# A change to a kernel

A Trainium2 kernel in Tile for eight cores. Each change is traced through the code before it is run; then its result is given, and at the end why.

## The inputs

From the reference program:

~~~python
D_MODEL = 1024
BATCH = 1
SEQ = 1024
DEPTH = 2
GRID_W = 64
CTX_LEN = 256
N_MIXERS = 2
HEAD_DIM = 64
NORM_EPS = 1e-6
ATTN_SCALE = HEAD_DIM ** -0.5
A_HEADS = 16
A_KV_HEADS = 4
A_GROUP = A_HEADS // A_KV_HEADS
A_WIDTH = A_HEADS * HEAD_DIM
A_KV_WIDTH = A_KV_HEADS * HEAD_DIM
A_IN = 2 * A_WIDTH + 2 * A_KV_WIDTH
ROPE_THETA = 10000.0
ROPE_AXIS_DIM = HEAD_DIM // 2
ROPE_HALF = ROPE_AXIS_DIM // 2
Q_BLOCK = 128
B_HEADS = 16
B_WIDTH = B_HEADS * HEAD_DIM
B_IN = 4 * B_WIDTH
WIN_R = 8
WIN_C = 16
N_A_LAYERS = (DEPTH + N_MIXERS - 1) // N_MIXERS
N_B_LAYERS = DEPTH // N_MIXERS
kernel_name = "hybrid_gqa_natten_prefix_dit"
_drawn_inputs = setup_float32
def setup_float32(seed: int = 0) -> dict:
    key = jax.random.key(0)
    ks = jax.random.split(key, 20)
    f32 = jnp.float32
    d = D_MODEL
    nrm = lambda k, shp, s: (jax.random.normal(k, shp, f32) * s)
    return {
        "x": nrm(ks[0], (BATCH, SEQ, d), 1.0),
        "c": nrm(ks[1], (BATCH, d), 1.0),
        "ctx": nrm(ks[2], (BATCH, CTX_LEN, d), 1.0),
        "c_ctx": nrm(ks[3], (d,), 1.0),
        "norm_g": 1.0 + nrm(ks[4], (DEPTH, d), 0.02),
        "w_mod": nrm(ks[5], (DEPTH, d, 3 * d), 0.5 * d ** -0.5),
        "b_mod": nrm(ks[6], (DEPTH, 3 * d), 0.01),
        "a_w_in": nrm(ks[7], (N_A_LAYERS, d, A_IN), d ** -0.5),
        "a_q_norm_g": 1.0 + nrm(ks[8], (N_A_LAYERS, HEAD_DIM), 0.02),
        "a_k_norm_g": 1.0 + nrm(ks[9], (N_A_LAYERS, HEAD_DIM), 0.02),
        "a_w_out": nrm(ks[10], (N_A_LAYERS, A_WIDTH, d), A_WIDTH ** -0.5),
        "b_w_in": nrm(ks[11], (N_B_LAYERS, d, B_IN), d ** -0.5),
        "b_rpb": nrm(ks[12], (N_B_LAYERS, B_HEADS, 2 * WIN_R - 1, 2 * WIN_C - 1), 0.02),
        "b_w_out": nrm(ks[13], (N_B_LAYERS, B_WIDTH, d), B_WIDTH ** -0.5),
        "final_norm_g": 1.0 + nrm(ks[14], (d,), 0.02),
    }
def setup_float32(seed=0):
    import zlib
    import numpy as np
    out = dict(_drawn_inputs(seed))
    spreads = {}
    factors = {'ctx': 3.171,
     'norm_g': 8.0,
     'b_mod': 8.0,
     'a_q_norm_g': 8.0,
     'a_k_norm_g': 8.0,
     'b_rpb': 59.029,
     'final_norm_g': 8.337}
    for name, (base, spread) in spreads.items():
        noise = np.random.default_rng([zlib.crc32(name.encode()), seed]).standard_normal(out[name].shape)
        drawn = base * np.exp(spread * noise) if base else spread * noise
        out[name] = __import__('jax').numpy.asarray(drawn.astype(out[name].dtype))
    for name, factor in factors.items():
        out[name] = (out[name] * factor).astype(out[name].dtype)
    return out
def setup_inputs():
    return {k: jnp.asarray(v).astype(jnp.bfloat16) for k, v in setup_float32(0).items()}
~~~

## The kernel

This version passes the check below.

~~~python
import numpy as np
import ml_dtypes
from concourse import bass, mybir
F32 = mybir.dt.float32
F32R = mybir.dt.float32r
F16 = mybir.dt.float16
BF = mybir.dt.bfloat16
ACT = mybir.ActivationFunctionType
ALU = mybir.AluOpType
AX = mybir.AxisListType
G8 = [list(range(8))]
NEG = -30000.0
CORES = ("core_a", "core_b", "hbm")
def input_shard_spec():
    return {
        "x": (None, CORES, None),
        "ctx": (None, CORES, None),
        "w_mod": (None, None, CORES),
        "b_mod": (None, CORES),
        "b_rpb": (None, CORES, None, None),
    }
def _tables():
    p = np.arange(128)
    d = p % 64
    axis, half, i = d // 32, (d % 32) // 16, d % 16
    inv = (10000.0 ** (-np.arange(0, 32, 2, dtype=np.float32) / 32)).astype(np.float32)
    tok = np.arange(1024)
    pos = np.stack([tok // 64, tok % 64]).astype(np.float32)
    ang = pos[axis] * inv[i][:, None]
    cos, sin = np.cos(ang), np.sin(ang) * np.where(half == 0, -1.0, 1.0)[:, None]
    tab = np.zeros((8, 128, 2, 160), np.float32)
    for r in range(8):
        tab[r, :, 0, :128] = cos[:, 128 * r:128 * r + 128]
        tab[r, :, 0, 128:] = 1.0
        tab[r, :, 1, :128] = sin[:, 128 * r:128 * r + 128]
    ident = np.eye(128, dtype=np.float32)
    block = (p[:, None] // 64 == p[None, :] // 64).astype(np.float32)
    cf = np.concatenate([ident, block], 1)
    c = np.arange(64)
    c0 = np.clip(c - 8, 0, 48)
    ok = (c[None] >= c0[:, None]) & (c[None] < c0[:, None] + 16)
    ms = np.where(ok, 0.0, NEG)
    mt = ms.T
    ch = np.zeros((128, 832), np.float32)
    ch[:, 0:128] = ident
    ch[:, 128:192] = 1.0
    ch[:, 192:256] = np.concatenate([mt, mt])
    ch[:, 256:320] = np.concatenate([ms, ms])
    j = np.arange(31)[:, None]
    y = np.arange(256)[None]
    ch[0:31, 320:576] = (y - 48 - j) % 64 == 0
    ch[0:31, 576:832] = (78 - y - j) % 64 == 0
    cb = np.zeros((128, 192), np.float32)
    cb[:, 0:128] = ident
    for h in range(2):
        for dr in range(15):
            cb[h * 15 + dr, 128 + h * 15 + dr] = 1.0
            cb[h * 15 + dr, 160 + h * 15 + 14 - dr] = 1.0
    return tab, cf, ch.astype(np.float16), cb.astype(ml_dtypes.bfloat16)
LO = [0, 0, 0, 2, 4, 6, 8, 8]
NR = [8, 8, 9, 9, 9, 9, 8, 8]
UL = [(0, 4), (0, 4), (0, 5), (1, 6), (2, 7), (3, 8), (4, 8), (4, 8)]
def kernel(tc, ins, outs):
    nc = tc.nc
    out = outs[0]
    V, S, P, T = nc.vector, nc.scalar, nc.gpsimd, nc.tensor
    tab_np, cf_np, ch_np, cb_np = _tables()
    tab_d = nc.inline_tensor(tab_np, name="tabd")
    cf_d = nc.inline_tensor(cf_np, name="cfd")
    ch_d = nc.inline_tensor(ch_np, name="chd")
    cb_d = nc.inline_tensor(cb_np, name="cbd")
    pid = nc.sync.partition_id()
    with tc.sbuf_pool(name="w", bufs=1) as wp, tc.sbuf_pool(name="k", bufs=1) as kp, \
            tc.sbuf_pool(name="t", bufs=2) as tp, \
            tc.psum_pool(name="pa", bufs=2) as pa, tc.psum_pool(name="pb", bufs=4) as pb:
        def bank(shape, dt=F32, name="bk"):
            return pb.tile(shape, dt, name=name, tag="bk")
        def big(shape, dt=F32, name="bg"):
            return pa.tile(shape, dt, name=name, tag="bg")
        S.preload_act_table_set("natural_log_exp_and_others")
        dma = nc.sync.dma_start
        def after(d, ref):
            tc.add_manual_dep(d.ins, ref.ins.name, mybir.DependencyInfo(
                mybir.DependencyClass.Sync, mybir.DependencyReason.DATA), reason="queue order")
        xci = kp.tile([128, 2, 1024], BF, name="xci", tag="VC")
        xin, cin = xci[:, 0], xci[0:32, 1]
        vec = kp.tile([16, 128], BF, name="vec")
        vec2 = kp.tile([32, 128], BF, name="vec2")
        cb = kp.tile([128, 192], BF, name="cb")
        cf = kp.tile([128, 256], F32, name="cf")
        ch = kp.tile([128, 832], F16, name="ch")
        tab = kp.tile([128, 2, 160], F32, name="tab")
        wm = [wp.tile([128, 8, 384], BF, name="wm0", tag="wm")]
        wa = wp.tile([128, 8, 2560], BF, name="wa", tag="wa")
        wao = wp.tile([128, 8, 1024], BF, name="wao", tag="wao")
        gfb = wp.tile([128, 1024], BF, name="gfb")
        rp = kp.tile([30, 31], BF, name="rp")
        V.memset(vec2[:], 0.0)
        wmv = ins["w_mod"].rearrange("l (k p) c -> l p k c", p=128)
        wav = ins["a_w_in"][0].rearrange("(k p) c -> p k c", p=128)
        wbv = ins["b_w_in"][0].rearrange("(k p) c -> p k c", p=128)
        dma(out=cb[:], in_=cb_d[:, :])
        dma(out=vec[0:8, :], in_=ins["c"][0].rearrange("(a b) -> a b", b=128))
        dma(out=vec[8:16, :], in_=ins["c_ctx"][:].rearrange("(a b) -> a b", b=128))
        dma(out=cin, in_=ins["ctx"][0])
        dma(out=xin, in_=ins["x"][0])
        dma(out=wm[0][:], in_=wmv[0])
        dma(out=vec2[0:16, :], in_=ins["norm_g"][:, :].rearrange("l (a b) -> (l a) b", b=128))
        dma(out=vec2[16:22, :], in_=ins["b_mod"][:, :].rearrange("l (a b) -> (l a) b", b=128))
        for u, nm in enumerate(("a_q_norm_g", "a_k_norm_g")):
            dma(out=vec2[22 + u:23 + u, :].rearrange("o (v d) -> o v d", v=2),
                in_=ins[nm][:, :].unsqueeze(1).broadcast_to([1, 2, 64]))
        dma(out=rp[:], in_=ins["b_rpb"][0].rearrange("h a b -> (h a) b"))
        dma(out=ch[:], in_=ch_d[:, :])
        dma(out=cf[:], in_=cf_d[:, :])
        dma(out=wa[:, :, 1024:1280], in_=wav[:, :, 1024:1280])
        idb, idf, idh = cb[:, 0:128], cf[:, 0:128], ch[:, 0:128]
        ones64 = ch[:, 128:192]
        onr = kp.tile([128, 128], F32R, name="onr")
        blr = kp.tile([128, 128], F32R, name="blr")
        one_f = tp.tile([128, 128], F32, name="one_f", tag="lnv")
        V.memset(one_f[:], 1.0)
        V.tensor_copy(onr[:], one_f[:])
        V.tensor_copy(blr[:], cf[:, 128:256])
        epsc = kp.tile([128, 1], F32, name="epsc")
        V.memset(epsc[:], 1e-6)
        c44 = kp.tile([128, 1], F32, name="c44")
        V.memset(c44[:], 44.0)
        vps = bank([128, 16], BF, "vps")
        T.transpose(vps[:], vec[:], idb[0:16, 0:16])
        cT = kp.tile([128, 16], F32, name="cT")
        V.tensor_copy(cT[:], vps[:])
        sc = kp.tile([128, 4, 16], F32, name="sc")
        V.tensor_scalar_max(sc[:, 0], cT[:], -44.0)
        S.activation(sc[:, 1], sc[:, 0], ACT.Exp, scale=-1.0)
        S.activation(sc[:, 2], sc[:, 1], ACT.Ln, bias=1.0)
        S.activation(sc[:, 1], sc[:, 2], ACT.Exp, scale=-1.0)
        V.tensor_mul(sc[:, 3], sc[:, 1], cT[:])
        sl = kp.tile([128, 8, 4], F16, name="sl")
        slv = sc[:, 3].rearrange("p (v k) -> p k v", v=2)
        V.tensor_copy(sl[:, :, 0:2], slv)
        V.tensor_sub(sl[:, :, 2:4], slv, sl[:, :, 0:2])
        def matvec(l):
            ps = bank([128, 3, 4], name="mps")
            for s in range(3):
                for k in range(8):
                    T.matmul(ps[:, s, :], wm[l][:, k, 128 * s:128 * s + 128], sl[:, k, :],
                             start=(k == 0), stop=(k == 7))
            return ps
        def modloc(l, ps):
            loc = kp.tile([128, 3, 2], F32, name=f"mloc{l}")
            tmp = kp.tile([128, 3, 2], F32, name=f"mtmp{l}")
            V.tensor_copy(tmp[:], ps[:, :, 0:2])
            V.tensor_add(loc[:], tmp[:], ps[:, :, 2:4])
            V.tensor_add(loc[:], loc[:],
                         vt[:, 16 + 3 * l:19 + 3 * l].unsqueeze(2).broadcast_to([128, 3, 2]))
            al = kp.tile([128, 8, 3, 2], F32, name=f"mall{l}")
            return loc, al
        def modsend(cc, recv, loc, al):
            return cc.remote_dma_broadcast_einops(
                al[:].rearrange("p r s v -> p r (s v)"), loc[:].rearrange("p s v -> p (s v)"),
                remote_sem=recv, repeat="R p f -> S p R f")
        def modfin(l, al):
            m = al[:].rearrange("p r s v -> p (r s) v")
            a = kp.tile([128, 2, 8], F32, name=f"a{l}")
            sh = kp.tile([128, 2, 8], F32, name=f"sh{l}")
            gt = kp.tile([128, 2, 8], F32, name=f"gt{l}")
            gn = (g0T, g1T)[l]
            for v in range(2):
                ref = V.scalar_tensor_tensor(a[:, v], m[:, 8:16, v], 1.0, gn, ALU.add, ALU.mult)
                V.tensor_copy(sh[:, v], m[:, 0:8, v])
                V.tensor_copy(gt[:, v], m[:, 16:24, v])
            return a, sh, gt, ref
        xT = kp.tile([128, 8, 160], F32, name="xT", tag="xT")
        sq0 = tp.tile([128, 8, 160], F32R, name="sq0", tag="x5")
        xp = bank([128, 8, 128], BF, "xp")
        xc = bank([128, 8, 32], BF, "xc")
        for k in range(8):
            T.transpose(xc[:, k, :], cin[:, 128 * k:128 * k + 128], idb[0:32, 0:32])
        for k in range(8):
            T.transpose(xp[:, k, :], xin[:, 128 * k:128 * k + 128], idb)
        V.tensor_copy(xT[:, :, 128:160], xc[:])
        S.activation(sq0[:, :, 128:160], xc[:], ACT.Square)
        for k in (0, 4):
            V.tensor_copy(xT[:, k:k + 4, 0:128], xp[:, k:k + 4])
            S.activation(sq0[:, k:k + 4, 0:128], xp[:, k:k + 4], ACT.Square)
        def ssq_mm(ps, sq, k0, n):
            for k in range(k0, k0 + n):
                T.matmul(ps[:], onr[:], sq[:, k, :], start=(k == 0), stop=(k == 7))
        def rstd_from(ps, name):
            lnv = tp.tile([128, 160], F32, name="lnv", tag="lnv")
            rb = kp.tile([128, 160], F32, name=name)
            S.activation(lnv[:], ps[:], ACT.Ln, scale=1.0 / 1024, bias=epsc[:])
            S.activation(rb[:], lnv[:], ACT.Exp, scale=-0.5)
            return rb
        vps2 = bank([128, 32], BF, "vps2")
        T.transpose(vps2[:], vec2[:], idb[0:32, 0:32])
        vt = kp.tile([128, 32], F32, name="vt")
        V.tensor_copy(vt[:], vps2[:])
        g0T, g1T = vt[:, 0:8], vt[:, 8:16]
        mps0 = matvec(0)
        rps0 = bank([128, 160], name="rps")
        ssq_mm(rps0, sq0, 0, 8)
        warm = bank([128, 512], name="warm")
        for k in range(9):
            T.matmul(warm[:], idb, xin[:, 0:512], start=True, stop=True)
        loc0, al0 = modloc(0, mps0)
        with tc.collective(replica_groups=G8, shared_outs=[al0[:]], sems=1) as cc:
            (recv,) = cc.sems
            inc = modsend(cc, recv, loc0, al0)
            cc.wait_inc(recv, inc, acquire=[al0[:]])
        rb0 = rstd_from(rps0, "rb0")
        h32 = tp.tile([128, 8, 160], F32, name="xn", tag="x5")
        for k in (0, 4):
            V.tensor_mul(h32[:, k:k + 4], xT[:, k:k + 4], rb0[:].unsqueeze(1).broadcast_to([128, 4, 160]))
            if k == 0:
                a0, sh0, gt0, mod_ref = modfin(0, al0)
        KAB = kp.tile([128, 9216], F16, name="KAB", tag="KAB")
        KA = KAB[:, 0:5120].rearrange("p (r g t) -> p r g t", r=8, g=4)
        KB = KAB[:, 5120:9216].rearrange("p (r g t) -> p r g t", r=8, g=4)
        KC = kp.tile([128, 4, 256], F16, name="KC", tag="KC")
        QB = kp.tile([128, 8, 2, 160], F16, name="QB", tag="QB")
        KBC = kp.tile([128, 4, 256], F16, name="KBC")
        for t_, v_ in ((QB, 0.0), (KBC, 1.0), (KB, 1.0)):
            P.memset(t_[64:128], v_)
        wm.append(wp.tile([128, 8, 384], BF, name="wm1", tag="wm"))
        for d in (
                dma(out=tab[:], in_=tab_d[bass.ds(pid, 1)].rearrange("o p a b -> (o p) a b")),
                dma(out=wa[:, :, 1280:1536], in_=wav[:, :, 1280:1536]),
                dma(out=wm[1][:], in_=wmv[1]),
                dma(out=wa[:, :, 0:512], in_=wav[:, :, 0:512]),
                dma(out=wa[:, :, 512:1024], in_=wav[:, :, 512:1024])):
            after(d, mod_ref)
        hhi = kp.tile([128, 8, 160], F16, name="hhi", tag="hhi")
        hlo = kp.tile([128, 8, 160], F16, name="hlo", tag="hlo")
        hc_ = h32[:, :, 128:160]
        V.tensor_mul(hc_, hc_, a0[:, 1].unsqueeze(2).broadcast_to([128, 8, 32]))
        V.tensor_add(hc_, hc_, sh0[:, 1].unsqueeze(2).broadcast_to([128, 8, 32]))
        for k in range(8):
            S.activation(h32[:, k, 0:128], h32[:, k, 0:128], ACT.Identity, scale=a0[:, 0, k:k + 1],
                         bias=sh0[:, 0, k:k + 1])
            if k % 2:
                kk = slice(k - 1, k + 1)
                V.tensor_copy(hhi[:, kk], h32[:, kk])
                V.tensor_sub(hlo[:, kk], h32[:, kk], hhi[:, kk])
        SHUF = [(i + 16) % 32 for i in range(32)]
        gsc = kp.tile([128, 2, 2], F32, name="gsc")
        V.tensor_scalar_mul(gsc[:, 0, 0:1], vt[:, 22:23], 0.125)
        V.tensor_copy(gsc[:, 0, 1:2], vt[:, 23:24])
        V.stream_shuffle(gsc[:, 1], gsc[:, 0], SHUF)
        gtab = kp.tile([128, 2, 2, 160], F32, name="gtab")
        for u in (1, 0):
            for w_ in range(2):
                P.tensor_scalar_mul(gtab[:, u, w_], tab[:, w_], gsc[:, w_, u:u + 1])
        def qk_proj(cols, n, pool=bank):
            ps = pool([128, n, 160], name="qps")
            for k in range(8):
                for m in range(n):
                    w_ = wa[:, k, cols + 128 * m:cols + 128 * m + 128]
                    T.matmul(ps[:, m, :], w_, hhi[:, k], start=(k == 0 and m == 0), stop=False,
                             skip_group_check=True)
                    T.matmul(ps[:, m, :], w_, hlo[:, k], start=False, stop=(k == 7), skip_group_check=True)
            return ps
        class Tail:
            def __init__(self, ps, n, u):
                self.ps, self.n, self.u = ps, n, u
                self.qg = tp.tile([128, n, 160], F32, name="qg", tag="qg")
                self.rot = tp.tile([128, n, 160], F32, name="rot", tag="rot")
                self.rs = tp.tile([128, n, 160], F32, name="rs", tag="rs")
            def a(self):
                n, ps = self.n, self.ps
                sq = tp.tile([128, n, 160], F32R, name="qsq", tag="qsq")
                self.sq_ref = S.activation(sq[:], ps[:], ACT.Square)
                self.ss = bank([128, n, 160], name="ssps")
                T.matmul(self.ss[:], blr[:], sq[:], start=True, stop=True)
                V.stream_shuffle(self.rot[:], ps[:], SHUF)
                P.tensor_mul(self.rot[:], self.rot[:], gtab[:, self.u, 1].unsqueeze(1).broadcast_to([128, n, 160]))
                V.tensor_mul(self.qg[:], ps[:], gtab[:, self.u, 0].unsqueeze(1).broadcast_to([128, n, 160]))
            def b(self):
                S.activation(self.rs[:], self.ss[:], ACT.Ln, scale=1.0 / 64, bias=epsc[:])
                S.activation(self.rs[:], self.rs[:], ACT.Exp, scale=-0.5)
                V.tensor_add(self.qg[:], self.qg[:], self.rot[:])
                V.tensor_mul(self.qg[:], self.qg[:], self.rs[:])
        kps = qk_proj(1024, 2)
        vsb = kp.tile([128, 256], F16, name="vsb")
        vcs = kp.tile([32, 256], F16, name="vcs")
        vp = bank([128, 256], name="vp")
        for k in range(8):
            T.matmul(vp[:], hhi[:, k, 0:128], wa[:, k, 1280:1536], start=(k == 0), stop=(k == 7))
        S.copy(vsb[:], vp[:])
        ks = kp.tile([128, 2, 2, 160], F16, name="ks")
        khi = kp.tile([64, 2, 160], F16, name="khi")
        kt = Tail(kps, 2, 1)
        kt.a()
        kt.b()
        kg = kt.qg
        V.tensor_copy(khi[:], kg[0:64])
        S.copy(ks[64:128, :, 1], kg[64:128])
        S.copy(ks[64:128, :, 0], kg[0:64])
        V.tensor_sub(ks[0:64, :, 0], kg[0:64], khi[:])
        ks_ref = V.tensor_sub(ks[0:64, :, 1], kg[64:128], ks[64:128, :, 1])
        vp2 = bank([32, 256], name="vp2")
        for k in range(8):
            T.matmul(vp2[:], hhi[:, k, 128:160], wa[:, k, 1280:1536], start=(k == 0), stop=(k == 7))
        S.copy(vcs[:], vp2[:])
        VA = kp.tile([128, 8, 256], F16, name="VA", tag="VA")
        VC = kp.tile([32, 8, 256], F16, name="VC", tag="VC")
        loc1, al1 = modloc(1, matvec(1))
        VXa = [tp.tile([128, 4, 576], F16, name="VX", tag="x5") for _ in range(2)]
        VX2 = kp.tile([128, 2, 576], F16, name="VX2", tag="VX2")
        def ones_of(t_):
            return t_[:, :, 0:512].rearrange("p c (g x) -> p c g x", x=128)[:, :, :, 0:64]
        def v_of(t_):
            return t_[:, :, 64:576].rearrange("p c (g x) -> p c g x", x=128)[:, :, :, 0:64]
        VC2 = kp.tile([128, 2, 256], F16, name="VC2")
        QA = kp.tile([128, 8, 2, 160], F16, name="QA", tag="QA")
        def q_out(qg, m0, n):
            ms = slice(m0, m0 + n)
            S.copy(QA[64:128, ms, 1], qg[64:128])
            S.copy(QA[0:64, ms, 0], qg[0:64])
            V.tensor_sub(QB[0:64, ms, 1], qg[64:128], QA[64:128, ms, 1])
            P.tensor_sub(QB[0:64, ms, 0], qg[0:64], QA[0:64, ms, 0])
            S.copy(QA[64:128, ms, 0], qg[0:64])
            V.tensor_copy(QA[0:64, ms, 1], QA[64:128, ms, 1])
        def kx(t_, tc_, g, kc):
            if kc < 8:
                return t_[:, kc, g, 0:128]
            return tc_[:, g, 128 * (kc - 8):128 * (kc - 8) + 128]
        zo = kp.tile([128, 8, 160], F16, name="zo", tag="zo")
        m16 = kp.tile([128, 16], F16, name="m16")
        mc16 = kp.tile([128, 4], F16, name="mc16")
        mx = kp.tile([128, 16, 3], F32, name="mx")
        def max_j(g, j):
            def qh(jj):
                return QA[:, 2 * g + jj // 2, jj % 2, 0:128]
            ab = [bank([128, 512], name="smx") for _ in range(2)]
            for q in range(2):
                T.matmul(ab[q][:], qh(j), KA[:, 4 * q:4 * q + 4, g, 0:128], start=True, stop=True)
            hd = 4 * g + j
            for q in range(2):
                V.reduce_max(mx[:, hd, q:q + 1], ab[q][:], axis=AX.X)
            if j % 2:
                ps = bank([128, 2, 256], name="smk")
                for q in range(2):
                    T.matmul(ps[:, q], qh(j - 1 + q), KC[:, g], start=True, stop=True)
                V.reduce_max(mx[:, hd - 1:hd + 1, 2], ps[:], axis=AX.X)
            if j == 3:
                V.reduce_max(m16[:, 4 * g:4 * g + 4], mx[:, 4 * g:4 * g + 4], axis=AX.X)
                ps = bank([128, 256], name="smc")
                for jj in range(4):
                    T.matmul(ps[32 * jj:32 * jj + 32], QA[:, 2 * g + jj // 2, jj % 2, 128:160], KC[:, g],
                             start=True, stop=True)
                V.reduce_max(mc16[:, g:g + 1], ps[:], axis=AX.X)
        def mrow(g):
            pr = bank([128, 512], name="mrow")
            for j in range(4):
                T.matmul(pr[64:65, 128 * j:128 * j + 128], m16[:, 4 * g + j:4 * g + j + 1], idh,
                         start=True, stop=True)
            S.activation(QB[64:65, 2 * g:2 * g + 2, :, 0:128],
                         pr[64:65, :].rearrange("o (a b t) -> o a b t", a=2, b=2), ACT.Copy, scale=-1.0)
            pr2 = bank([128, 128], name="mrow2")
            T.matmul(pr2[64:65, :], mc16[:, g:g + 1], idh, start=True, stop=True)
            S.activation(QB[64:65, 2 * g:2 * g + 2, :, 128:160],
                         pr2[64:65, :].rearrange("o (a b t) -> o a b t", a=2, b=2), ACT.Copy, scale=-1.0)
        def vx(g, kc, par):
            t_ = VXa[kc // 4][:, kc % 4] if kc < 8 else VX2[:, kc - 8]
            return t_[:, 128 * g + 64 * (1 - par):128 * g + 64 * (1 - par) + 128]
        def gated(g, o_, n_, sl_):
            rl = tp.tile([128, 2, n_], F32, name="rl", tag=f"rl{n_}")
            S.activation(rl[0:64], o_[64:128, 0], ACT.Ln)
            S.activation(rl[64:128], o_[0:64, 1], ACT.Ln)
            S.activation(rl[:], rl[:], ACT.Exp, scale=-1.0)
            V.tensor_mul(rl[:], rl[:], sz[:, 2 * g:2 * g + 2, sl_])
            V.tensor_mul(zo[0:64, 2 * g:2 * g + 2, sl_], o_[0:64, 0], rl[0:64])
            V.tensor_mul(zo[64:128, 2 * g:2 * g + 2, sl_], o_[64:128, 1], rl[64:128])
        def qab(g):
            return (QA[:, 2 * g:2 * g + 2].rearrange("p a b t -> p (a b) t"),
                    QB[:, 2 * g:2 * g + 2].rearrange("p a b t -> p (a b) t"))
        pts, ols, cqs = {}, {}, {}
        def st_(g, c2):
            qa, qb = qab(g)
            st = big([128, 2, 4, 128], name="st")
            for u in range(2):
                kc = 2 * c2 + u
                T.matmul(st[:, u], kx(KA, KC, g, kc), qa[:, :, 0:128], start=True, stop=False)
                T.matmul(st[:, u], kx(KB, KBC, g, kc), qb[:, :, 0:128], start=False, stop=True)
            pt = tp.tile([128, 2, 2, 2, 128], F16, name="pt", tag="pt")
            S.activation(pt[:].rearrange("p u a b t -> p (u a b t)"), st[:].rearrange("p u a t -> p (u a t)"),
                         ACT.Exp)
            pts[g, c2] = pt
        def pv_(g, c2):
            if c2 == 0:
                ols[g] = bank([128, 2, 2, 128], name="ol")
            for u in range(2):
                kc = 2 * c2 + u
                for par in range(2):
                    T.matmul(ols[g][:, par], vx(g, kc, par), pts[g, c2][:, u, :, par, :],
                             start=(kc == 0 and par == 0), stop=(kc == 9), skip_group_check=True)
        def cst_(g):
            qa, qb = qab(g)
            cq = bank([128, 384], name="cq") if g < 3 else big([128, 384], name="cq")
            stc = cq[:, 0:256].rearrange("p (u a t) -> p u a t", u=2, a=4)
            for u in range(2):
                T.matmul(stc[:, u], kx(KA, KC, g, 8 + u), qa[:, :, 128:160], start=True, stop=False)
                T.matmul(stc[:, u], kx(KB, KBC, g, 8 + u), qb[:, :, 128:160], start=False, stop=True)
            ptc = tp.tile([128, 2, 2, 2, 32], F16, name="ptc", tag="ptc")
            S.activation(ptc[:].rearrange("p u a b t -> p (u a b t)"), cq[:, 0:256], ACT.Exp)
            cqs[g] = (cq, ptc)
        def cpv_(g):
            cq, ptc = cqs[g]
            olc = cq[:, 256:384].rearrange("p (q a t) -> p q a t", q=2, a=2)
            for u in range(2):
                for par in range(2):
                    T.matmul(olc[:, par], vx(g, 8 + u, par), ptc[:, u, :, par, :], start=(u == 0 and par == 0),
                             stop=(u == 1), skip_group_check=True)
        def fin_(g):
            gated(g, ols[g], 128, slice(0, 128))
            gated(g, cqs[g][0][:, 256:384].rearrange("p (q a t) -> p q a t", q=2, a=2), 32, slice(128, 160))
        raw = [kp.tile([128, 64, 30], F16, name=f"raw{d}", tag=f"raw{d}") for d in range(2)]
        rpf = kp.tile([31, 2, 32], F16, name="rpf")
        def bias_raw0():
            rps = bank([31, 2, 32], name="rpps")
            for d in range(2):
                T.matmul(rps[:, d, :], rp[:], cb[0:30, 128 + 32 * d:160 + 32 * d], start=True, stop=True)
            V.tensor_copy(rpf[:], rps[:])
        def bias_raw(i):
            d, q4 = i // 4, i % 4
            b0 = 320 + 256 * d
            ps = bank([128, 16, 30], name="bps")
            for c in range(16):
                cc_ = q4 * 16 + c
                T.matmul(ps[:, c, :], ch[0:31, b0 + 63 - cc_:b0 + 191 - cc_], rpf[:, 1 - d, 0:30],
                         start=True, stop=True)
            S.copy(raw[d][:, 16 * q4:16 * q4 + 16], ps[:])
        def bias_tables():
            BTe = kp.tile([128, 2, 14, 64], F16, name="BTe")
            BTi = kp.tile([128, 2, 10, 64], F16, name="BTi")
            BSe = kp.tile([128, 2, 14, 64], F16, name="BSe")
            BSi = kp.tile([128, 2, 832], F16, name="BSi")
            for d, Be in ((0, BTe), (1, BSe)):
                for h in range(2):
                    for rho in range(2):
                        pr = slice(64 * rho, 64 * rho + 64)
                        st = h * 15 + 1 - rho
                        P.tensor_add(Be[pr, h], raw[d][pr, :, st:st + 14].rearrange("p c f -> p f c"),
                                     ch[pr, 192 + 64 * d:256 + 64 * d].unsqueeze(1).broadcast_to([64, 14, 64]))
            P.tensor_copy(BTi[:], BTe[:, :, 2:12])
            P.memset(BTi[:, :, 0], NEG)
            P.memset(BTi[64:128, :, 1], NEG)
            P.memset(BTi[0:64, :, 9], NEG)
            P.memset(BSi[:, :, 576:832], 0.0)
            BSv = BSi[:, :, 0:576].rearrange("p h (e c) -> p h e c", c=64)
            P.tensor_copy(BSv, BSe[:, :, 2:11])
            P.memset(BSv[0:64, :, 8], NEG)
            P.memset(BSv[64:128, :, 0], NEG)
            return BTe, BTi, BSe, BSi
        sz = kp.tile([128, 8, 160], F16, name="sz", tag="sz")
        def silu_from(dst, ps, n):
            zc = kp.tile([128, n], F32, name="zc", tag="zc")
            ze = tp.tile([128, n], F32, name="ze", tag="ze")
            S.activation(zc[:], ps, ACT.Relu, bias=c44[:])
            S.activation(ze[:], zc[:], ACT.Exp, scale=-1.0, bias=c44[:])
            S.activation(ze[:], ze[:], ACT.Ln, bias=1.0)
            S.activation(ze[:], ze[:], ACT.Exp, scale=-1.0)
            return lambda: V.tensor_mul(dst, ze[:], ps)
        def z_(b):
            n = (3, 3, 2)[b]
            ps = bank([128, n, 160], name="zps")
            for m in range(n):
                for k in range(8):
                    c_ = 1536 + 128 * (3 * b + m)
                    T.matmul(ps[:, m, :], wa[:, k, c_:c_ + 128], hhi[:, k], start=(k == 0), stop=(k == 7))
            return silu_from(sz[:, 3 * b:3 * b + n].rearrange("p a b -> p (a b)"), ps[:].rearrange("p a b -> p (a b)"), n * 160)
        ENG = mybir.EngineType
        with tc.manual_schedule(engines={ENG.PE, ENG.Activation, ENG.DVE, ENG.Pool}):
            for t_ in (VXa[0], VXa[1], VX2):
                P.memset(ones_of(t_), 1.0)
                P.memset(t_[:, :, 512:576], 1.0)
            with tc.collective(replica_groups=G8, shared_outs=[KAB[:, 0:5120], VA[:], VC[:], al1[:]], sems=1) as cc:
                (recv,) = cc.sems
                inc = cc.remote_dma_broadcast_einops(
                    KA.rearrange("p r g t -> p r (g t)"), ks[:].rearrange("p m a t -> p (m a t)"),
                    remote_sem=recv, repeat="R p f -> S p R f")
                inc += cc.remote_dma_broadcast_einops(VA[:], vsb[:], remote_sem=recv, repeat="R p f -> S p R f")
                inc += cc.remote_dma_broadcast_einops(VC[:], vcs[:], remote_sem=recv, repeat="R p f -> S p R f")
                inc += modsend(cc, recv, loc1, al1)
                tl = [None] * 4
                qps = [qk_proj(0, 2, big), qk_proj(256, 2, big)]
                tl[0] = Tail(qps[0], 2, 0)
                tl[0].a()
                for d in (
                        dma(out=wa[:, :, 1536:2048], in_=wav[:, :, 1536:2048]),
                        dma(out=wa[:, :, 2048:2560], in_=wav[:, :, 2048:2560])):
                    after(d, tl[0].sq_ref)
                tl[0].b()
                qps.append(qk_proj(512, 2, big))
                cc.wait_inc(recv, inc, acquire=[KAB[:, 0:5120], VA[:], VC[:], al1[:]])
            for a in range(4):
                dma(out=VC2[32 * a:32 * a + 32], in_=VC[:].rearrange("p (b a) c -> p a b c", a=4)[:, a])
            ctx_k = KA[:, :, :, 128:160].rearrange("p r g t -> p g r t")
            q_out(tl[0].qg, 0, 2)
            kref = V.tensor_copy(KC[:].rearrange("p g (r t) -> p g r t", r=8), ctx_k)
            for d in (
                    dma(out=wao[:], in_=ins["a_w_out"][0].rearrange("(k p) c -> p k c", p=128)),
                    dma(out=gfb[:], in_=ins["final_norm_g"][:].rearrange("(o c) -> o c", o=1).broadcast_to([128, 1024]))):
                after(d, kref)
            wbA = wp.tile([128, 8, 2560], BF, name="wbA", tag="wa")
            wbB = wp.tile([128, 8, 512], BF, name="wbB", tag="wm")
            for a, c_ in enumerate((1024, 1536, 0, 512, 2048)):
                after(dma(out=wbA[:, :, 512 * a:512 * a + 512], in_=wbv[:, :, c_:c_ + 512]), kref)
            after(dma(out=wbB[:], in_=wbv[:, :, 2560:3072]), kref)
            max_j(0, 0)
            tl[1] = Tail(qps[1], 2, 0)
            tl[1].a()
            for r in range(4):
                P.tensor_copy(KB[0:64, r], KA[64:128, r, :, 0:128])
            max_j(0, 1)
            qps.append(qk_proj(768, 2, big))
            tl[1].b()
            q_out(tl[1].qg, 2, 2)
            max_j(0, 2)
            tl[2] = Tail(qps[2], 2, 0)
            tl[2].a()
            zm = z_(0)
            max_j(0, 3)
            for r in range(4, 8):
                P.tensor_copy(KB[0:64, r], KA[64:128, r, :, 0:128])
            P.tensor_copy(KBC[0:64], KC[64:128])
            P.tensor_copy(v_of(VX2), VC2[:].rearrange("p c (g d) -> p c g d", g=4))
            mrow(0)
            zm()
            for i in range(2):
                V.tensor_copy(v_of(VXa[i]), VA[:, 4 * i:4 * i + 4].rearrange("p c (g d) -> p c g d", g=4))
            tl[2].b()
            zm = z_(1)
            st_(0, 0)
            max_j(1, 0)
            zm()
            for g in range(4):
                for c2 in range(5):
                    s_ = 5 * g + c2
                    if c2 < 4:
                        st_(g, c2 + 1)
                    else:
                        cst_(g)
                        if g < 3:
                            st_(g + 1, 0)
                    if g < 3 and c2 < 3:
                        max_j(g + 1, c2 + 1)
                    elif g < 2 and c2 == 4:
                        max_j(g + 2, 0)
                    elif g == 3 and c2 == 2:
                        yproj(0, range(6))
                    if g < 3 and c2 == 3:
                        mrow(g + 1)
                    pv_(g, c2)
                    if s_ == 0:
                        tl[3] = Tail(qps[3], 2, 0)
                        tl[3].a()
                        q_out(tl[2].qg, 4, 2)
                        tl[3].b()
                    if s_ == 1:
                        zm = z_(2)
                    if s_ == 2:
                        zm()
                        q_out(tl[3].qg, 6, 2)
                        bias_raw0()
                        a1, sh1, gt1, _ = modfin(1, al1)
                    if 3 <= s_ < 11:
                        bias_raw(s_ - 3)
                    if s_ == 11:
                        BTe, BTi, BSe, BSi = bias_tables()
                    if c2 == 4:
                        cpv_(g)
                        fin_(g)
                        if g == 3:
                            yproj(1, range(6))
                            yproj(2, range(6))
                    if g == 3 and c2 == 0:
                        y3 = [bank([128, n, 160], name="yps") for n in (3, 3, 2)]
                        def yproj(b, ks_):
                            for k in ks_:
                                for m in range((3, 3, 2)[b]):
                                    mm = 3 * b + m
                                    T.matmul(y3[b][:, m], wao[:, k, 128 * mm:128 * mm + 128], zo[:, k],
                                             start=(k == 0 and m == 0), stop=(k == 7), skip_group_check=True)
                    if s_ == 6:
                        shx = kp.tile([128, 8, 160], F16, name="shx", tag="hlo")
                        P.tensor_copy(shx[:, :, 0:128], sh1[:, 0].unsqueeze(2).broadcast_to([128, 8, 128]))
                        P.tensor_copy(shx[:, :, 128:160], sh1[:, 1].unsqueeze(2).broadcast_to([128, 8, 32]))
                        gb = kp.tile([128, 1024], F16, name="gb", tag="VC")
                        dg = kp.tile([128, 8, 128], F16, name="dg", tag="zc")
                        on16 = kp.tile([128, 128], F16, name="on16")
                        V.memset(on16[:], 1.0)
                        V.tensor_mul(dg[:], idh.unsqueeze(1).broadcast_to([128, 8, 128]),
                                     gt1[:, 0].unsqueeze(2).broadcast_to([128, 8, 128]))
                    if s_ in (11, 12):
                        a = s_ - 11
                        ps = bank([128, 512], name="gps")
                        T.matmul(ps[:], on16[:], dg[:, 4 * a:4 * a + 4].rearrange("p a b -> p (a b)"),
                                 start=True, stop=True)
                        S.copy(gb[:, 512 * a:512 * a + 512], ps[:])
            wbZ = kp.tile([128, 8, 1024], BF, name="wbZ", tag="KAB")
            for a in range(2):
                dma(out=wbZ[:, :, 512 * a:512 * a + 512], in_=wbv[:, :, 3072 + 512 * a:3584 + 512 * a])
            x1 = kp.tile([128, 8, 160], F32, name="x1")
            xa = tp.tile([128, 8, 162], F16, name="xa", tag="x5")
            sq1 = tp.tile([128, 8, 160], F32R, name="sq1", tag="x5")
            QT = kp.tile([128, 2, 1024], F16, name="QT", tag="VA")
            P.memset(QT[64:128], 0.0)
            for b in range(3):
                yproj(b, (6, 7))
            for v in range(2):
                V.tensor_copy(xa[:, :, 160 + v:161 + v], sh1[:, v].unsqueeze(2))
            for b, n in enumerate((3, 3, 2)):
                ms = slice(3 * b, 3 * b + n)
                for m in range(n):
                    mm = 3 * b + m
                    V.scalar_tensor_tensor(x1[:, mm, 0:128], y3[b][:, m, 0:128], gt0[:, 0, mm:mm + 1],
                                           xT[:, mm, 0:128], ALU.mult, ALU.add)
                    S.activation(xa[:, mm, 0:128], x1[:, mm, 0:128], ACT.Copy, scale=a1[:, 0, mm:mm + 1])
                cs = x1[:, ms, 128:160]
                V.tensor_mul(cs, y3[b][:, :, 128:160], gt0[:, 1, ms].unsqueeze(2).broadcast_to([128, n, 32]))
                V.tensor_add(cs, cs, xT[:, ms, 128:160])
                P.tensor_mul(xa[:, ms, 128:160], cs, a1[:, 1, ms].unsqueeze(2).broadcast_to([128, n, 32]))
                if b < 2:
                    P.tensor_mul(sq1[:, ms], x1[:, ms], x1[:, ms])
                else:
                    S.activation(sq1[:, ms], x1[:, ms], ACT.Square)
            KT = kp.tile([128, 2, 1280], F16, name="KT", tag="xT")
            P.memset(KT[64:128], 1.0)
            snd = kp.tile([128, 2, 8, 160], F16, name="snd", tag="QA")
            rcv = kp.tile([128, 2, 8, 160], F16, name="rcv", tag="QB")
            ks1, qs1, kr, qr = snd[:, 0], snd[:, 1], rcv[:, 0], rcv[:, 1]
            vs1 = kp.tile([128, 8, 160], F16, name="vs1", tag="sz")[:]
            vr = kp.tile([128, 8, 160], F16, name="vr", tag="raw0")[:]
            zs1 = kp.tile([128, 8, 128], F16, name="zs1", tag="KC")[:]
            sz1 = kp.tile([128, 8, 128], F16, name="sz1", tag="zo")[:]
            h1 = kp.tile([128, 8, 160], F16, name="h1")
            ogt = kp.tile([128, 2, 8, 128], F16, name="ogt", tag="raw1")
            og, oT = ogt[:, 0], ogt[:, 1]
            m1 = kp.tile([128, 8, 2], F16, name="m1")
            junk = kp.tile([128, 512], F16, name="junk", tag="hhi")
            MB = ((0, 3), (3, 3), (6, 2))
            def wA(base):
                return lambda m, k: wbA[:, k, base + 128 * m:base + 128 * m + 128]
            def wV(m, k):
                return wA(2048)(m, k) if m < 4 else wbB[:, k, 128 * m - 512:128 * m - 384]
            def proj(pool, w_of, src, nt, b):
                m0, n = MB[b]
                ps = pool([128, n, nt], name="p1")
                for k in range(8):
                    for m in range(n):
                        T.matmul(ps[:, m], w_of(m0 + m, k), src[:, k, 0:nt], start=(k == 0 and m == 0),
                                 stop=(k == 7), skip_group_check=True)
                return ps
            def bc(n, w):
                return rb1[:, 0:w].unsqueeze(1).broadcast_to([128, n, w])
            pk = [proj(big, wA(0), xa, 162, 0), proj(big, wA(0), xa, 162, 1)]
            rps1 = bank([128, 160], name="rps1")
            ssq_mm(rps1, sq1, 0, 8)
            pk.append(proj(bank, wA(0), xa, 162, 2))
            rb1 = rstd_from(rps1, "rb1")
            for b in range(3):
                m0, n = MB[b]
                ms = slice(m0, m0 + n)
                tk = tp.tile([128, n, 160], F32, name="tk", tag="qg")
                V.tensor_mul(tk[:], pk[b][:, :, 0:160], bc(n, 160))
                V.tensor_add(ks1[:, ms, 0:128], tk[:, :, 0:128], pk[b][:, :, 160:161].broadcast_to([128, n, 128]))
                V.tensor_add(ks1[:, ms, 128:160], tk[:, :, 128:160],
                             pk[b][:, :, 161:162].broadcast_to([128, n, 32]))
            pq = [proj(pool, wA(1024), xa, 162, b) for b, pool in enumerate((bank, bank, big))]
            for k in range(0, 8, 2):
                th = tp.tile([128, 2, 160], F32, name="th", tag="rot")
                V.tensor_mul(th[:], xa[:, k:k + 2, 0:160], bc(2, 160))
                V.tensor_add(h1[:, k:k + 2], th[:], shx[:, k:k + 2])
            for b in range(3):
                m0, n = MB[b]
                tk = tp.tile([128, n, 128], F32, name="tk", tag="qg")
                V.scalar_tensor_tensor(tk[:], pq[b][:, :, 0:128], 0.125, bc(n, 128), ALU.mult, ALU.mult)
                V.scalar_tensor_tensor(qs1[:, m0:m0 + n, 0:128], pq[b][:, :, 160:161].broadcast_to([128, n, 128]),
                                       0.125, tk[:], ALU.mult, ALU.add)
            V1 = tp.tile([128, 10, 192], F16, name="V1", tag="x5")
            s1, s2, s3 = {}, {}, {}
            def mx_mm(t):
                c0 = LO[t] // 2
                s1[t] = [bank([128, 512], name="s1") for _ in range(2)]
                for h in range(2):
                    T.matmul(s1[t][h][:], QT[:, h, 128 * t:128 * t + 128], KT[:, h, 128 * c0:128 * c0 + 512],
                             start=True, stop=True)
                s2[t] = bank([128, 2, 256], name="s2")
                for h in range(2):
                    T.matmul(s2[t][:, h], QT[:, h, 128 * t:128 * t + 128], KT[:, h, 1024:1280], start=True, stop=True)
            def mr_mm(t, tx):
                s3[tx] = ps = bank([128, 384], name="s3")
                if tx < 8 and 2 <= tx <= 5:
                    c0 = LO[tx] // 2
                    for h in range(2):
                        T.matmul(ps[:, 256 + 64 * h:320 + 64 * h], QT[:, h, 128 * tx:128 * tx + 128],
                                 KT[:, h, 128 * c0 + 512:128 * c0 + 576], start=True, stop=True)
                if t >= 0:
                    for h in range(2):
                        T.matmul(ps[64:65, 128 * h:128 * h + 128], m1[:, t, h:h + 1], idh, start=True, stop=True)
                    S.activation(QT[64:65, :, 128 * t:128 * t + 128],
                                 ps[64:65, 0:256].rearrange("o (h t) -> o h t", h=2), ACT.Copy, scale=-1.0)
            def mx_red(t):
                inter = 2 <= t <= 5
                mx = tp.tile([128, 2, 3], F32, name="mx1", tag="mx1")
                w_ = 3 if inter else 2
                if inter:
                    for h in range(2):
                        V.tensor_tensor_reduce(junk[:, 0:64], s3[t][:, 256 + 64 * h:320 + 64 * h],
                                               BSi[:, h, 512:576], 1.0, -3e38, ALU.add, ALU.max, mx[:, h, 2:3])
                for h in range(2):
                    if inter:
                        b1 = BSi[:, h, 0:512]
                    else:
                        e0 = LO[t] - 2 * t + 7 - 1
                        b1 = BSe[:, h, e0:e0 + 8].rearrange("p e c -> p (e c)")
                    V.tensor_tensor_reduce(junk[:], s1[t][h][:], b1, 1.0, -3e38, ALU.add, ALU.max, mx[:, h, 0:1])
                V.reduce_max(mx[:, :, 1], s2[t][:], axis=AX.X)
                V.reduce_max(m1[:, t], mx[:, :, 0:w_], axis=AX.X)
            pts1, olp = {}, {}
            def st1_(t):
                inter = 2 <= t <= 5
                u0, u1 = UL[t]
                nu = u1 - u0
                nb = nu + 2
                for h in range(2):
                    st = big([128, nb, 128], name="st1")
                    q = QT[:, h, 128 * t:128 * t + 128]
                    for i in range(nb):
                        kcol = 128 * (u0 + i) if i < nu else 1024 + 128 * (i - nu)
                        T.matmul(st[:, i], KT[:, h, kcol:kcol + 128], q, start=True, stop=(i >= nu))
                        if i < nu:
                            f0 = 2 * t - 2 * (u0 + i)
                            b_ = BTi[:, h, f0 + 4:f0 + 6] if inter else BTe[:, h, f0 + 6:f0 + 8]
                            T.matmul(st[:, i], idh, b_.rearrange("p f c -> p (f c)"), start=False, stop=True)
                    pt = tp.tile([128, 7, 128], F16, name=f"pt1{h}", tag=("pt", "pt1")[h])
                    S.activation(pt[:, 0:nb], st[:], ACT.Exp)
                    pts1[t, h] = pt
            def pv1_(t):
                u0, u1 = UL[t]
                nu = u1 - u0
                nb = nu + 2
                if t % 2 == 0:
                    olp[t // 2] = bank([128, 2, 2, 128], name="ol1")
                ol = olp[t // 2][:, t % 2]
                for i in range(nb):
                    vi = u0 + i if i < nu else 8 + i - nu
                    for h in range(2):
                        T.matmul(ol[:, h], V1[:, vi, 64 * h:64 * h + 128], pts1[t, h][:, i],
                                 start=(i == 0 and h == 0 and t % 2 == 0), stop=(i == nb - 1), skip_group_check=True)
            def gate1_(p):
                ol = olp[p]
                rl = tp.tile([128, 2, 128], F32, name="rl1", tag="rl128")
                S.activation(rl[0:64], ol[64:128, :, 0], ACT.Ln)
                S.activation(rl[64:128], ol[0:64, :, 1], ACT.Ln)
                S.activation(rl[:], rl[:], ACT.Exp, scale=-1.0)
                V.tensor_mul(rl[:], rl[:], sz1[:, 2 * p:2 * p + 2])
                for h in range(2):
                    r_ = slice(64 * h, 64 * h + 64)
                    V.tensor_mul(og[r_, 2 * p:2 * p + 2], ol[r_, :, h], rl[r_])
            late = wp.tile([128, 16384], F16, name="late", tag="wa")
            wo2 = late[:, 0:8192].rearrange("p (k c) -> p k c", k=8)
            RA = late[:, 8192:16384].bitcast(BF).rearrange("p (r c) -> p r c", r=8)
            wbo = wp.tile([128, 8, 1024], BF, name="wbo", tag="wao")
            wbov = ins["b_w_out"][0].rearrange("(k p) c -> p k c", p=128)
            with tc.collective(replica_groups=G8, shared_outs=[kr, qr, vr, sz1], sems=4) as cc:
                def xch(i, dst, src):
                    inc = cc.remote_dma_broadcast_einops(dst, src, remote_sem=cc.sems[i],
                                                         rearrange="R p S f -> S p R f")
                    cc.wait_inc(cc.sems[i], inc, acquire=[dst])
                xch(0, kr, ks1)
                xch(1, qr[:, :, 0:128], qs1[:, :, 0:128])
                for h in range(2):
                    r_ = slice(64 * h, 64 * h + 64)
                    V.tensor_copy(KT[0:64, h, 0:1024].rearrange("p (r t) -> p r t", r=8), kr[r_, :, 0:128])
                    V.tensor_copy(KT[0:64, h, 1024:1280].rearrange("p (r t) -> p r t", r=8), kr[r_, :, 128:160])
                V.memset(V1[:, :, 64:128], 1.0)
                for b in range(3):
                    m0, n = MB[b]
                    ps = proj(bank, wV, h1, 160, b)
                    S.copy(vs1[:, m0:m0 + n], ps[:])
                xch(2, vr, vs1)
                for h in range(2):
                    r_ = slice(64 * h, 64 * h + 64)
                    q_ref = V.tensor_copy(QT[0:64, h].rearrange("p (r t) -> p r t", r=8), qr[r_, :, 0:128])
                mx_mm(0)
                mx_red(0)
                def zp(b):
                    m0, n = MB[b]
                    ps = proj(big if b < 2 else bank, lambda m, k: wbZ[:, k, 128 * m:128 * m + 128], h1, 128, b)
                    return silu_from(zs1[:, m0:m0 + n].rearrange("p a b -> p (a b)"),
                                     ps[:].rearrange("p a b -> p (a b)"), n * 128)
                zm = zp(0)
                mx_mm(1)
                mr_mm(0, 9)
                mx_red(1)
                zm()
                zm = zp(1)
                zp2 = zp(2)
                zm()
                zp2()
                xch(3, sz1, zs1)
                vt1 = bank([128, 8, 128], F16, name="vt1")
                vt2 = bank([128, 2, 128], F16, name="vt2")
                for r in range(8):
                    T.transpose(vt1[:, r], vr[:, r, 0:128], idh)
                for r in range(8):
                    T.transpose(vt2[32 * (r % 4):32 * (r % 4) + 32, r // 4], vr[:, r, 128:160], idh)
                for h in range(2):
                    V.tensor_copy(V1[:, 0:8, 128 * h:128 * h + 64], vt1[:, :, 64 * h:64 * h + 64])
                    V.tensor_copy(V1[:, 8:10, 128 * h:128 * h + 64], vt2[:, :, 64 * h:64 * h + 64])
            for a in range(2):
                d = dma(out=wbo[:, 4 * a:4 * a + 4], in_=wbov[:, 4 * a:4 * a + 4])
                after(d, q_ref)
            for t in range(9):
                if t < 8:
                    st1_(t)
                    mr_mm(t + 1 if t < 7 else -1, t + 2)
                    if t < 6:
                        mx_mm(t + 2)
                        mx_red(t + 2)
                    P.tensor_mul(wo2[:, t], wbo[:, t], gb[:])
                if t > 0:
                    pv1_(t - 1)
                    if t % 2 == 0:
                        gate1_(t // 2 - 1)
            with tc.collective(replica_groups=G8, shared_outs=[oT], sems=1) as cc:
                inc = cc.remote_dma_broadcast_einops(oT, og, remote_sem=cc.sems[0], rearrange="R p S f -> S p R f")
                cc.wait_inc(cc.sems[0], inc, acquire=[oT])
            fin = big([128, 2, 512], name="fin")
            for a in range(2):
                for k in range(4):
                    T.matmul(fin[:, a, 128 * k:128 * k + 128], x1[:, 4 * a + k, 0:128], idf, start=(k == 0), stop=False,
                             skip_group_check=True)
            for a in range(2):
                for k in range(8):
                    T.matmul(fin[:, a], oT[:, k], wo2[:, k, 512 * a:512 * a + 512], start=False, stop=(k == 7),
                             skip_group_check=True)
            ssq = kp.tile([128, 4], F32, name="ssq")
            V.memset(ssq[:], 0.0)
            sqj = kp.tile([128, 512], F16, name="sqj", tag="hhi")
            for a in range(2):
                S.activation(sqj[:], fin[:, a], ACT.Square, accum_out=ssq[:, a:a + 1])
            V.tensor_add(ssq[:, 2:3], ssq[:, 0:1], ssq[:, 1:2])
            S.activation(ssq[:, 3:4], ssq[:, 2:3], ACT.Ln, scale=1.0 / 1024, bias=epsc[:])
            S.activation(ssq[:, 3:4], ssq[:, 3:4], ACT.Exp, scale=-0.5)
            res = kp.tile([128, 1024], BF, name="res", tag="QA")
            for a in range(2):
                V.scalar_tensor_tensor(res[:, 512 * a:512 * a + 512], fin[:, a], ssq[:, 3:4],
            gfb[:, 512 * a:512 * a + 512], ALU.mult, ALU.mult)
            with tc.collective(replica_groups=G8, shared_outs=[RA], sems=1) as cc:
                (recv,) = cc.sems
                inc = cc.remote_dma_broadcast_einops(RA, res[:], remote_sem=recv, repeat="R p f -> S p R f")
                cc.wait_inc(recv, inc, acquire=[RA])
            for a in range(2):
                nc.sync.dma_start(out=out[0].rearrange("(r p) c -> p r c", p=128)[:, 4 * a:4 * a + 4],
                                  in_=RA[:, 4 * a:4 * a + 4])
~~~

## The check

Each version is built for the chip and then run in the instruction-level simulator with its race detector on. The run must end, and the outputs must be finite and agree with the reference within bounds. A version can fail by a data race, a semaphore race, a deadlock, NaN or inf, wrong values, a read of memory that it has not written, or a refusal by the build. The simulator fills memory that was never written with NaN and refuses most reads of bytes that still belong to an earlier tile. Tile gives a tile its slot at its first write; tiles of one tag take their slots in the order in which the code first writes them, while other ready work may be reordered; a deadlock over slots is found when the kernel is built.

## Change 1, to the kernel above

~~~diff
--- before.py
+++ after.py
@@ -1,6 +1,8 @@
 import numpy as np
 import ml_dtypes
 from concourse import bass, mybir
+from concourse.libnrt import PhysicalAddress
+from concourse.replica_groups import get_dma_mask_from_physical, logical_to_physical_core_id
 F32 = mybir.dt.float32
 F32R = mybir.dt.float32r
 F16 = mybir.dt.float16
@@ -60,6 +62,19 @@
 LO = [0, 0, 0, 2, 4, 6, 8, 8]
 NR = [8, 8, 9, 9, 9, 9, 8, 8]
 UL = [(0, 4), (0, 4), (0, 5), (1, 6), (2, 7), (3, 8), (4, 8), (4, 8)]
+def _route(arm, rank):
+    node = arm.node_id_4
+    lg = arm.logical - arm.logical % 8 + rank
+    return PhysicalAddress.from_phys(logical_to_physical_core_id(lg, node, trn_type="TRN2"), node_id=node)
+def _send_root(tc, cc, sem, dst, src):
+    for arm in tc.SwitchCoreId([mybir.EngineType.Pool], n=512):
+        me = arm.logical % 8
+        to = _route(arm, 0)
+        cc.remote_dma(dst[:, me], src, remote_sem=sem, pid=to.pnc, routing_id=to.rid,
+                      dma_engine_mask=get_dma_mask_from_physical(arm.pa.phys, to.phys))
+        if me == 0:
+            inc = sum(bin(get_dma_mask_from_physical(_route(arm, r).phys, to.phys)).count("1") for r in range(8))
+            cc.wait_inc(sem, inc, acquire=[dst])
 def kernel(tc, ins, outs):
     nc = tc.nc
     out = outs[0]
@@ -851,10 +866,8 @@
             for a in range(2):
                 V.scalar_tensor_tensor(res[:, 512 * a:512 * a + 512], fin[:, a], ssq[:, 3:4],
             gfb[:, 512 * a:512 * a + 512], ALU.mult, ALU.mult)
-            with tc.collective(replica_groups=G8, shared_outs=[RA], sems=1) as cc:
-                (recv,) = cc.sems
-                inc = cc.remote_dma_broadcast_einops(RA, res[:], remote_sem=recv, repeat="R p f -> S p R f")
-                cc.wait_inc(recv, inc, acquire=[RA])
-            for a in range(2):
-                nc.sync.dma_start(out=out[0].rearrange("(r p) c -> p r c", p=128)[:, 4 * a:4 * a + 4],
-                                  in_=RA[:, 4 * a:4 * a + 4])
+        with tc.collective(replica_groups=G8, shared_outs=[RA], sems=1) as cc:
+            _send_root(tc, cc, cc.sems[0], RA, res[:])
+        for a in range(2):
+            nc.sync.dma_start(out=out[0].rearrange("(r p) c -> p r c", p=128)[:, 4 * a:4 * a + 4],
+                              in_=RA[:, 4 * a:4 * a + 4])
~~~

### Trace

1. The diff, hunk by hunk.
   - Imports: `PhysicalAddress`, `get_dma_mask_from_physical` and `logical_to_physical_core_id` are new names at module level.
   - Helpers: `_route(arm, rank)` builds a physical address for a rank in the group of eight. `_send_root` opens 512 arms on Pool. Each arm issues one `cc.remote_dma` into `dst[:, me]` on rank 0, and the arm with `me == 0` adds `cc.wait_inc`.
   - Tail: the last collective and the two output DMAs move from 12 to 8 spaces. `remote_dma_broadcast_einops(RA, res[:], ...)` and its unconditional `wait_inc` go. Buffers touched: `RA` (half of `late`, tag "wa"), `res` (tag "QA"), `cc.sems[0]`, and `out`. No PSUM bank and no new tile.

2. Does the dedent leave the pools? `with tc.sbuf_pool(...)` stands at 4 spaces and its body at 8. `with tc.manual_schedule(...)` stands at 8 with its body at 12. The moved lines are therefore outside the manual schedule but inside all five pools. `RA`, `res`, `out` and `tc` are still bound and the slots are still held. No allocation is added, so no space sum is needed.

3. Are the shapes right? `res` is [128, 1024] BF. `RA` is `late[:, 8192:16384].bitcast(BF)` rearranged with r=8, so [128, 8, 1024] and `dst[:, me]` is [128, 1024]. For me=0 it starts at byte 16384 of `late`, for me=3 at 22528, for me=7 at 30720 and ends at 32768, the end of `late`. Source and destination are both BF in SBUF, 2 KiB per partition. In bounds and disjoint between senders.

4. The ranks: for logical 5, `lg = 5 - 5 + 0 = 0`; for logical 13, `13 - 5 + 0 = 8`. Each group of eight sends to its own first member. The masks take (sender, root) on both sides: the sender uses `arm.pa.phys, to.phys`, and the root sums `_route(arm, r).phys, to.phys` for r = 0..7, itself included. The root also sends to itself, since `cc.remote_dma` stands before the `if`. Eight sends and eight terms agree.

5. Can the root's wait be met early? It asks for the sum over all eight senders on one semaphore. The Trainium skill says a DMA's semaphore counts participating engines, and that only the full count means that the data has landed. Waiting for the whole sum leaves no partial count that could pass, provided each engine in the mask adds 1 for `remote_dma`. That rate is in the builder and not printed, so it cannot be closed from these lines. Nothing printed contradicts it either: no other increment goes to this semaphore, which has its own collective with `sems=1`.

6. Is `res` complete before it is sent? `V.scalar_tensor_tensor(res[:, ...])` writes both halves for a = 0 and 1, and the send reads `res[:]` as a declared operand. Tile orders a reader after its writers, so leaving the manual schedule does not remove that dependency. On core 0 the output DMA reads `RA`, which `acquire=[dst]` names. That edge is present on the root.

7. Next, what do ranks 1 to 7 hold in `RA`? Before the change each core broadcast with `repeat="R p f -> S p R f"`, so every core received eight rows, and every core ran `wait_inc(recv, inc, acquire=[RA])`. Now take rank 1: its arm runs `to = _route(arm, 0)` and sends to rank 0's `RA[:, 1]`. The `if me == 0` is false, so there is no wait. No sender has `to` equal to rank 1. Rank 4 and rank 7 run the same way. Each of these seven cores receives zero bytes in `RA`.

8. Does anything else write `RA` on those cores? `late` has one local writer: `P.tensor_mul(wo2[:, t], wbo[:, t], gb[:])` for t = 0..7, and `wo2` is `late[:, 0:8192]`, bytes 0 to 16384. The bytes from 16384 to 32768 have no local writer under the name `late`. `shared_outs=[RA]` is a declaration and moves no data.

9. What lies under those bytes? Tag "wa" in pool "w" has bufs=1. It held `wa`, then `wbA`, each 8 × 2560 × 2 = 40960 bytes per partition, then `late` at 32768. The five `dma(out=wbA[:, :, 512 * a:512 * a + 512], ...)` loads fill all of `wbA`. On ranks 1 to 7, bytes 16384 to 32768 therefore still contain `wbA` weights, which belong to an earlier tile.

10. Are they read there? The last two lines are `nc.sync.dma_start(out=out[0]..., in_=RA[:, 4 * a:4 * a + 4])` for a = 0 and 1. They stand outside `_send_root`, at 8 spaces, with no arm and no test on `pid`. Every core issues them: a=0 reads rows 0..3 (bytes 16384 to 24576), a=1 reads rows 4..7. On rank 0 they are new data. On ranks 1 to 7 they are bytes that `late` never received, which is exactly the read that the simulator refuses.

11. Could such a read be harmless because only rank 0's `out` is compared? That would excuse wrong contents, but the refusal applies to the read, before any comparison. Whether the collective's declaration marks `RA` as owned on a core where nothing lands is inside the builder and is not printed. If it does mark it, ranks 1 to 7 would put finite weights in `out`; the run would then fail by values if all outputs are compared, or pass if only the root's is.

12. Remaining places. Non-root cores may reach the end before the root does. They wait for nothing from the group, so no cycle forms, and the root's wait is fed by sends that precede every wait. Among the Pool instructions before the arms are the `wo2` multiplications, long complete through the dependency of `fin`. The remote sends are not DMA transposes, and no crossbar transpose is in this kernel (`T.transpose` runs on the tensor engine), so the hang that the Trainium skill gives for transposes beside remote writes does not arise. The 512 arms concern only instruction size and the unseen switch.

13. Weighing. The root's path holds together as far as it is printed: slots, sums, masks and acquire agree. The fault is on the other seven cores, which keep an unconditional read of `RA` although the change removed its only writer and wait there. It is met on every schedule, because no transfer to them exists. The forecast is a refused read of `RA` bytes that still belong to `wbA`, at the output DMAs of ranks 1 to 7. Wrong values on those cores rank second, and a pass with only the root's output compared remains possible.

Verdict before the run: it reads memory that it has not written, or goes out of bounds (chance of passing: 30 in 100).

### Result

The version read memory that it had not written, or went out of bounds.

~~~text
concourse.bass_interp.WorkerFailure: Worker process crashed during simulation: 4 (exit code 1), 7 (exit code 1), 8 (exit code 1)
Worker 4 raised RuntimeError: Attempt to read data for sbuf tensor late_1776 (id: 169) accessed memory that's potentially conflicting with
- wbA_570 (line 522, id: 77)
(The other workers' errors are in this exception's `raised`, and on stderr.)
~~~

## Trying a fix

Steps 7 to 10 found it: `RA` lies in `late_1776` (id 169), and the refused bytes still belong to `wbA_570` (line 522, id 77). The unconditional output DMAs are at fault. They must run only in the `me == 0` arm, where the gathered rows land and the count is announced.

~~~diff
--- before.py
+++ after.py
@@ -67,5 +67,5 @@
     lg = arm.logical - arm.logical % 8 + rank
     return PhysicalAddress.from_phys(logical_to_physical_core_id(lg, node, trn_type="TRN2"), node_id=node)
-def _send_root(tc, cc, sem, dst, src):
+def _send_root(tc, cc, sem, dst, src, out):
     for arm in tc.SwitchCoreId([mybir.EngineType.Pool], n=512):
         me = arm.logical % 8
@@ -76,4 +76,7 @@
             inc = sum(bin(get_dma_mask_from_physical(_route(arm, r).phys, to.phys)).count("1") for r in range(8))
             cc.wait_inc(sem, inc, acquire=[dst])
+            for a in range(2):
+                tc.nc.gpsimd.dma_start(out=out[0].rearrange("(r p) c -> p r c", p=128)[:, 4 * a:4 * a + 4],
+                                       in_=dst[:, 4 * a:4 * a + 4])
 def kernel(tc, ins, outs):
     nc = tc.nc
@@ -868,6 +871,3 @@
             gfb[:, 512 * a:512 * a + 512], ALU.mult, ALU.mult)
         with tc.collective(replica_groups=G8, shared_outs=[RA], sems=1) as cc:
-            _send_root(tc, cc, cc.sems[0], RA, res[:])
-        for a in range(2):
-            nc.sync.dma_start(out=out[0].rearrange("(r p) c -> p r c", p=128)[:, 4 * a:4 * a + 4],
-                              in_=RA[:, 4 * a:4 * a + 4])
+            _send_root(tc, cc, cc.sems[0], RA, res[:], out)
~~~

Only the root reads `RA`, inside the arm whose announced count covers all eight sends, so no other core touches the old `wbA` bytes. The DMAs move to the Pool queue because the switch is opened on Pool; no tile or byte is added. Three risks remain: the other ranks' `out` may be compared although it is no longer written, the mask sum may not be the real count, and plain DMAs inside an arm may be refused. A pass is somewhat likelier than not. Chance of passing: 62 in 100.

The patched version passed the check.

The pass confirms that DMAs in the `me == 0` arm end the refused read, and that the check accepts seven cores that do not write `out`. The patched version was not run on a chip. The patch cures the fault and keeps the gather, but gives up the output DMAs on the sync queue. "They must run only in the `me == 0` arm" is too strong: another switch after the collective, guarded by the same test, is a second place, not run.

## Why change 1 failed

The rule, from the check's text: most reads of bytes that still belong to an earlier tile are refused, here those of the output DMAs.

By the tools' rule `cc.wait_inc`, as called here, declares a count and moves no data, and the join pads the other arms up to the largest. The root's wait therefore neither filled `RA` on the seven other cores nor stopped their reads.

In the earlier passing kernel `remote_dma_broadcast_einops(RA, res[:], ..., repeat=...)` filled all eight rows on every core.

On a chip, by this code, the failing version would copy stale finite weights to `out` on seven cores, with no hang. Since a version that leaves `out` unwritten there passes, the check evidently does not need those outputs. If the caller also takes only the root's, the chip loses nothing (not run).

The trace in hindsight. The forecast was right. Steps 7 to 10 decided it, and they hold. The sums 40960, 32768, 22528 and 30720 recount correctly.

Step 11's doubt is settled: `shared_outs=[RA]` did not give those bytes to `late` on a core that receives nothing. Step 5 rested on an unseen increment rate; the patched version keeps the same masks and sum and passes, which answers it for the simulator only. Step 12 left the switch unseen. Its "They wait for nothing from the group" is too strong: the peers in a collective wait for its ready signals. The pass of the patched version shows that this closes no cycle in the simulator.

Step 13 ranked wrong values second. In the patched version seven cores still lack the result and do not write `out`, and the check accepts it.

To carry over. When a broadcast to all cores becomes a gather to one root, list every later read of the receive buffer that still runs on all cores, and check who writes those bytes on the cores that receive nothing. A wait declared in the root's arm writes no bytes elsewhere.
